# A change to a kernel

A Trainium2 kernel in raw Bass. Each change is traced through the code before it is run; then its result is given, and at the end why.

## The inputs

From the reference program:

~~~python
D_MODEL = 1024
BATCH = 1
SEQ = 2048
DEPTH = 1
HEAD_DIM = 64
MIX_WIDTH = D_MODEL
RWKV_WIDTH = MIX_WIDTH // 2
ATTN_WIDTH = MIX_WIDTH - RWKV_WIDTH
RWKV_HEADS = RWKV_WIDTH // HEAD_DIM
ATTN_Q_HEADS = ATTN_WIDTH // HEAD_DIM
ATTN_KV_HEADS = 2
ATTN_GROUP = ATTN_Q_HEADS // ATTN_KV_HEADS
DECAY_LORA = 64
ICLR_LORA = 64
GATE_LORA = 128
N_DIRS = 2
WINDOW = 128
BLOCK = 128
REL_BUCKETS = 32
REL_MAX_DIST = 128
D_FF = ((8 * D_MODEL // 3 + 127) // 128) * 128
CONV_WIDTH = 3
NORM_EPS = 1e-6
LNX_EPS = 64e-5
RWKV_SPLITS = [RWKV_WIDTH, 2 * RWKV_WIDTH, 3 * RWKV_WIDTH,
               3 * RWKV_WIDTH + DECAY_LORA, 3 * RWKV_WIDTH + DECAY_LORA + ICLR_LORA]
RWKV_COLS = 3 * RWKV_WIDTH + DECAY_LORA + ICLR_LORA + GATE_LORA
KV_COLS = ATTN_KV_HEADS * HEAD_DIM
ATTN_COLS = ATTN_WIDTH + 2 * KV_COLS
N_IN = RWKV_COLS + ATTN_COLS
kernel_name = "hybrid_rwkv7_swa_convglu_encoder"
_drawn_inputs = setup_inputs
def setup_inputs(seed: int = 0) -> dict:
    key = jax.random.key(seed)
    ks = jax.random.split(key, 26)
    L, C = DEPTH, RWKV_WIDTH
    nrm = lambda k, shape, s: jax.random.normal(k, shape, jnp.float32) * s
    return {
        "x": nrm(ks[0], (BATCH, SEQ, D_MODEL), 1.0),
        "g_mix": 1.0 + nrm(ks[1], (L, D_MODEL), 0.02),
        "w_in": nrm(ks[2], (L, D_MODEL, N_IN), D_MODEL ** -0.5),
        "mu_prev": jax.random.uniform(ks[3], (L, RWKV_COLS), jnp.float32, 0.0, 0.5),
        "mu_next": jax.random.uniform(ks[4], (L, RWKV_COLS), jnp.float32, 0.0, 0.5),
        "w0": jax.random.uniform(ks[5], (L, N_DIRS, C), jnp.float32, -6.5, -1.0),
        "w2": nrm(ks[6], (L, N_DIRS, DECAY_LORA, C), 0.1),
        "a0": nrm(ks[7], (L, N_DIRS, C), 0.3),
        "a2": nrm(ks[8], (L, N_DIRS, ICLR_LORA, C), 0.5 * ICLR_LORA ** -0.5),
        "g2": nrm(ks[9], (L, GATE_LORA, C), GATE_LORA ** -0.5),
        "k_k": 0.85 + nrm(ks[10], (L, C), 0.05),
        "k_a": 1.0 + nrm(ks[11], (L, C), 0.05),
        "r_k": nrm(ks[12], (L, RWKV_HEADS, HEAD_DIM), 0.1),
        "lnx_w": 1.0 + nrm(ks[13], (L, C), 0.02),
        "lnx_b": nrm(ks[14], (L, C), 0.01),
        "q_gain": 1.0 + nrm(ks[15], (L, HEAD_DIM), 0.02),
        "k_gain": 1.0 + nrm(ks[16], (L, HEAD_DIM), 0.02),
        "rel_bias": nrm(ks[17], (REL_BUCKETS, ATTN_Q_HEADS), 0.3),
        "sink": nrm(ks[18], (L, ATTN_Q_HEADS), 0.5),
        "w_out": nrm(ks[19], (L, MIX_WIDTH, D_MODEL), MIX_WIDTH ** -0.5),
        "g_ffn": 1.0 + nrm(ks[20], (L, D_MODEL), 0.02),
        "w_up": nrm(ks[21], (L, D_MODEL, 2 * D_FF), D_MODEL ** -0.5),
        "conv_w": nrm(ks[22], (L, CONV_WIDTH, 2 * D_FF), CONV_WIDTH ** -0.5),
        "conv_b": nrm(ks[23], (L, 2 * D_FF), 0.01),
        "w_down": nrm(ks[24], (L, D_FF, D_MODEL), D_FF ** -0.5),
    }
def setup_inputs(seed=0):
    import zlib
    import numpy as np
    out = dict(_drawn_inputs(seed))
    spreads = {}
    factors = {'g_mix': 3.504,
     'w2': 4.276,
     'lnx_w': 28.062,
     'lnx_b': 60.821,
     'q_gain': 8.0,
     'k_gain': 8.0,
     'rel_bias': 7.87,
     'sink': 8.0,
     'g_ffn': 12.647,
     'conv_b': 24.917}
    for name, (base, spread) in spreads.items():
        noise = np.random.default_rng([zlib.crc32(name.encode()), seed]).standard_normal(out[name].shape)
        drawn = base * np.exp(spread * noise) if base else spread * noise
        out[name] = __import__('jax').numpy.asarray(drawn.astype(out[name].dtype))
    for name, factor in factors.items():
        out[name] = (out[name] * factor).astype(out[name].dtype)
    return out
~~~

## The kernel

This version passes the check below. Parts that the changes do not touch are left out, as marked.

~~~python
from contextlib import ExitStack
import numpy as np
import concourse.bass as bass
from concourse import mybir
ALU = mybir.AluOpType
ACT = mybir.ActivationFunctionType
AX_X = mybir.AxisListType.X
F32 = mybir.dt.float32
F32R = mybir.dt.float32r
P = 128
T = 2048
DM = 1024
# ... lines 13 to 188 left out
def attn_project_block(nc, K):
    with ExitStack() as ctx:
# ... lines 191 to 206 left out
        with nc.Block() as block:
# ... lines 208 to 214 left out
            def _(pe):
                def sums(g):
# ... lines 217 to 228 left out
                for m in range(QK + 1):
                    for n in range(TN):
# ... lines 231 to 243 left out
                        if 1 <= g <= VG:
                            sums(g - 1)
# ... lines 246 to 1164 left out
                        tt(H[d][:, :, :], H[d][:, :, :],
                           dec_live[d][:, :].unsqueeze(2).to_broadcast([P, RU, P]), ALU.mult).then_inc(
                            S["h2"][d], 1)
                def prep0(c):
                    for f in (prep_scan, prep_scaled):
                        for d in range(2):
                            f(c, d)
                chunks(dve, prep0, main)
        end_phase(nc, {(n, d): s[d] for n, s in S.items() for d in range(2)} | {"i": init})
def finish_rwkv_block(nc, K):
    STEPS = TN * RU
    with ExitStack() as ctx:
        sb = lambda n, s: ctx.enter_context(nc.sbuf_tensor("finish_" + n, s, F32))
        ps = lambda n, s: ctx.enter_context(nc.psum_tensor("finish_" + n, s, F32))
        S = semaphores(nc, ctx, "finish", [
            "mean", "square_mean", "dot", "gate", "centred", "norm0", "key3", "bonus", "with_bonus", "done",
            "squared", "log", "inv", "norm1", "key1", "key0", "key2", "attn_in", "w_in", "rkv_in0",
            "rkv_in1", "rest"])
        rkv = sb("rkv", [P, 2, NT // L, 3 * RU, L])
        icl = sb("icl", [P, 2, 2, NT // L, RU, L])
        g2 = sb("g2", [P, RW])
        yc, sq, inv, z, key, bonus = (sb(n, [P, 2, NT]) for n in ("yc", "sq", "inv", "z", "key", "bonus"))
        rest = sb("rest", [P, RU])
        p_mean, p_var, p_dot, p_gate = (ps(n, [P, 2, NT]) for n in ("p_mean", "p_var", "p_dot", "p_gate"))
        by_chunk = lambda ap: ap.rearrange("p (c t) -> p c t", t=L)
        def done(eng, name, g):
            if g >= 0:
                eng.wait_ge(S[name], g + 1)
        def steps(eng, *stages):
            for g in range(STEPS + len(stages) - 1):
                for lag, stage in reversed(list(enumerate(stages))):
                    if 0 <= g - lag < STEPS:
                        step = g - lag
                        n, u = step // RU, step % RU
                        stage(step, step % 2, n, n % 2, u)
        def stepsA(eng, *stages):
            for g in range(STEPS + len(stages) - 1):
                for lag, stage in enumerate(stages):
                    if 0 <= g - lag < STEPS:
                        step = g - lag
                        n, u = step // RU, step % RU
                        stage(step, step % 2, n, n % 2, u)
        toks = lambda n: slice(n * NT, (n + 1) * NT)
        loaded = lambda eng, n: eng.wait_ge(S[f"rkv_in{n % 2}"], 48 * (n // 2 + 1))
        with nc.Block() as block:
            @block.sync
            def _(sp):
                for n in range(TN):
                    at = slice(n * (NT // L), (n + 1) * (NT // L))
                    for name in ("bonus", "key3", "key2", "key0"):
                        done(sp, name, (n - 1) * RU - 1)
                    sp.dma_start(rkv[:, n % 2].rearrange("p c m t -> p c (m t)"),
                                 K.rkv.rearrange("c p m t -> p c (m t)")[:, at, :]).then_inc(
                        S[f"rkv_in{n % 2}"], 16)
                    for d in range(2):
                        g = GATES.index(f"iclr{d}") * RU * L
                        sp.dma_start(icl[:, n % 2, d].rearrange("p c m t -> p c (m t)"),
                                     K.gates.rearrange("c p m t -> p c (m t)")[:, at, g:g + RU * L]).then_inc(
                            S[f"rkv_in{n % 2}"], 16)
                    if n == 0:
                        sp.dma_start(g2[:, :], K.d["g2"]).then_inc(S["w_in"], 16)
                sp.dma_start(K.attn[:, :, :], K.attn_out).then_inc(S["attn_in"], 16)
                sp.wait_ge(S["attn_in"], 16)
            @block.tensor
            def _(pe):
                ones = K.const("heads_ones")
                def mean(g, b, n, nb, u):
                    done(pe, "centred", g - 2)
                    pe.matmul(p_mean[:, b], ones, K.y[:, u, toks(n)], start=True, stop=True).then_inc(
                        S["mean"], 1)
                def sums(g, b, n, nb, u):
                    done(pe, "squared", g)
                    done(pe, "log", g - 2)
                    pe.matmul(p_var[:, b], ones, sq[:, b], start=True, stop=True).then_inc(
                        S["square_mean"], 1)
                    done(pe, "key3", g)
                    done(pe, "bonus", g - 2)
                    pe.matmul(p_dot[:, b], ones, key[:, b], start=True, stop=True).then_inc(S["dot"], 1)
                    if g == 0:
                        pe.wait_ge(S["w_in"], 16)
# ... lines 1245 to 1251 stand in the diff
                act.wait_ge(S["rest"], 1)
                def key_and_square(g, b, n, nb, u):
                    done(act, "key0", g)
                    nc.scalar.activation(key[:, b], key[:, b], ACT.Identity, scale=K.vec("k_a", u),
                                         bias=rest[:, u:u + 1]).then_inc(S["key1"], 1)
                    done(act, "centred", g)
                    done(act, "square_mean", g - 2)
                    nc.scalar.activation(sq[:, b], yc[:, b], ACT.Square).then_inc(S["squared"], 1)
                def inverse_root(g, b, n, nb, u):
                    done(act, "square_mean", g)
                    done(act, "norm0", g - 2)
                    nc.scalar.activation(inv[:, b], p_var[:, b], ACT.Ln, scale=1.0 / HD,
                                         bias=K.vec("ln_eps")).then_inc(S["log"], 1)
                    done(act, "log", g)
                    nc.scalar.activation(inv[:, b], inv[:, b], ACT.Exp, scale=-0.5).then_inc(S["inv"], 1)
                def affine(g, b, n, nb, u):
# ... lines 1268 to 1274 stand in the diff
                def iclr_sum(g, b, n, nb, u):
                    loaded(pool, n)
                    done(pool, "dot", g - 2)
                    tt(by_chunk(key[:, b]), icl[:, nb, 0, :, u, :], icl[:, nb, 1, :, u, :],
                       ALU.add).then_inc(S["key0"], 1)
                def times_k(g, b, n, nb, u):
                    done(pool, "key1", g)
                    tt(by_chunk(key[:, b]), by_chunk(key[:, b]), rkv[:, nb, :, RU + u, :],
                       ALU.mult).then_inc(S["key2"], 1)
                stepsA(pool, iclr_sum, times_k)
            @block.vector
            def _(dve):
                nc.vector.tensor_scalar(rest[:, :], K.vec("k_a"), -2.0, 2.0, ALU.mult, ALU.add).then_inc(
                    S["rest"], 1)
                tt = nc.vector.tensor_tensor
                stt = nc.vector.scalar_tensor_tensor
                def centre(g, b, n, nb, u):
                    done(dve, "mean", g)
                    done(dve, "squared", g - 2)
                    done(dve, "norm0", g - 2)
                    stt(out=yc[:, b], in0=p_mean[:, b], scalar=-1.0 / HD, in1=K.y[:, u, toks(n)],
                        op0=ALU.mult, op1=ALU.add).then_inc(S["centred"], 1)
                def key_and_norm(g, b, n, nb, u):
                    done(dve, "key2", g)
                    stt(out=by_chunk(key[:, b]), in0=by_chunk(key[:, b]), scalar=K.vec("r_k", u),
                        in1=rkv[:, nb, :, u, :], op0=ALU.mult, op1=ALU.mult).then_inc(S["key3"], 1)
                    done(dve, "inv", g)
                    done(dve, "with_bonus", g - 2)
                    done(dve, "done", g - 2)
                    tt(z[:, b], yc[:, b], inv[:, b], ALU.mult).then_inc(S["norm0"], 1)
                def bonus_and_gate(g, b, n, nb, u):
                    done(dve, "dot", g)
                    tt(by_chunk(bonus[:, b]), by_chunk(p_dot[:, b]), rkv[:, nb, :, 2 * RU + u, :],
                       ALU.mult).then_inc(S["bonus"], 1)
                    done(dve, "bonus", g)
                    done(dve, "norm1", g)
                    tt(z[:, b], z[:, b], bonus[:, b], ALU.add).then_inc(S["with_bonus"], 1)
                    done(dve, "with_bonus", g)
                    done(dve, "gate", g)
                    tt(K.y[:, u, toks(n)], z[:, b], p_gate[:, b], ALU.mult).then_inc(S["done"], 1)
                steps(dve, centre, key_and_norm, bonus_and_gate)
        end_phase(nc, S)
def out_project_block(nc, K):
    MP = KD // 2
    with ExitStack() as ctx:
        sb = lambda n, s, t=F32: ctx.enter_context(nc.sbuf_tensor("out_" + n, s, t))
        S = semaphores(nc, ctx, "out", ["w_in0", "w_in1", "x_in", "w_hi", "w_lo", "mix_hi", "mix_lo",
                                        "summed", "added", "saved"])
        w = sb("w", [P, 2, 2, KD, P])
        w_hi = sb("w_hi", [P, 2, 2, P], F32R)
        w_lo = sb("w_lo", [P, 2, 2, P], F32R)
        mix_hi = sb("mix_hi", [P, 2, T], F32R)
        mix_lo = sb("mix_lo", [P, 2, T], F32R)
        xt = sb("xt", [P, 2, T])
        p_o = ctx.enter_context(nc.psum_tensor("out_p", [P, 2, TN, NT], F32))
        mix = lambda k: K.y[:, k] if k < RU else K.attn[:, k - RU]
        steps = [(mp, k) for mp in range(MP) for k in range(KD)]
        with nc.Block() as block:
            @block.sync
            def _(sp):
                def save(mp):
                    for i in range(2):
                        sp.wait_ge(S["added"], (2 * mp + i + 1) * TN)
                        sp.dma_start(K.x2_dram[2 * mp + i], K.x2[:, 2 * mp + i]).then_inc(S["saved"], 16)
                for mp in range(MP):
                    if mp >= 2:
                        sp.wait_ge(S["w_lo"], (mp - 1) * KD)
                    for i in range(2):
                        sp.dma_start(w[:, mp % 2, i], K.d["w_out"][2 * mp + i]).then_inc(
                            S[f"w_in{mp % 2}"], 16)
                    if mp >= 1:
                        save(mp - 1)
                    sp.dma_start(xt[:, :, :], K.d["xT"][:, 2 * mp:2 * mp + 2, :]).then_inc(S["x_in"], 16)
                save(MP - 1)
                sp.wait_ge(S["saved"], 16 * KD)
            @block.tensor
            def _(pe):
                for g, (mp, k) in enumerate(steps):
                    b = g % 2
                    pe.wait_ge(S["w_lo"], g + 1)
                    pe.wait_ge(S["mix_lo"], g + 1)
                    for i in range(2):
                        for n in range(TN):
                            if k == 0 and mp >= 1:
                                pe.wait_ge(S["added"], ((mp - 1) * 2 + i) * TN + n + 1)
                            toks = slice(n * NT, (n + 1) * NT)
                            product(pe, p_o[:, i, n], w_hi[:, b, i], w_lo[:, b, i], mix_hi[:, b, toks],
                                    mix_lo[:, b, toks], k == 0, k == KD - 1).then_inc(S["summed"], 1)
            SUMS = 2 * TN
            @block.scalar
            def _(act):
                for g, (mp, k) in enumerate(steps):
                    b = g % 2
# ... lines 1368 to 1373 left out
            def _(dve):
                def split(g):
                    mp, k = steps[g]
# ... lines 1377 to 1384 left out
                for g, (mp, k) in enumerate(steps):
                    if g + 1 < len(steps):
# ... lines 1387 to 1745 left out
~~~

## The check

Each version is built for the chip and then run in the instruction-level simulator with its race detector on. The run must end, and the outputs must be finite and agree with the reference within bounds. A version can fail by a data race, a semaphore race, a deadlock, NaN or inf, wrong values, a read of memory that it has not written, or a refusal by the build. The simulator fills memory that was never written with NaN and refuses most reads of bytes that still belong to an earlier tile. The race detector takes semaphore waits and drains, with what follows from them, as order. Queue order serves between TensorE's matmuls and transposes, except in the row-tile case below; on another engine it does not order a compute instruction's write after an earlier compute instruction's read, whatever the distance. It also counts as data races, when nothing orders them, two engines on one PSUM bank and 32-partition quadrant, reads included; two matmuls from different row tiles of one tiling mode into one bank and quadrant; and two Pool instructions in which different Q7 cores both read or both write the same 16 partitions, the cores being counted from each operand's start partition. A wait on an engine's compute instruction covers its earlier compute instructions. Most reads of SBUF or PSUM bytes last written under another tensor's name are refused, padding included.

## Change 1, to the kernel above

~~~diff
--- before.py
+++ after.py
@@ -1245,7 +1245,7 @@
                     done(pe, "done", g - 2)
                     pe.matmul(p_gate[:, b], g2[:, u * P:(u + 1) * P], K.xg[:, toks(n)], start=True,
                               stop=True).then_inc(S["gate"], 1)
-                stepsA(pe, mean, sums)
+                steps(pe, mean, sums)
             @block.scalar
             def _(act):
                 act.preload_act_table_set("natural_log_exp_and_others")
@@ -1268,7 +1268,7 @@
                     done(act, "norm0", g)
                     nc.scalar.activation(z[:, b], z[:, b], ACT.Identity, scale=K.vec("lnx_w", u),
                                          bias=K.vec("lnx_b", u)).then_inc(S["norm1"], 1)
-                steps(act, key_and_square, inverse_root, affine)
+                stepsA(act, key_and_square, inverse_root, affine)
             @block.gpsimd
             def _(pool):
                 tt = nc.gpsimd.tensor_tensor
~~~

### Trace

1. Hunk one, tensor queue: `stepsA(pe, mean, sums)` becomes `steps(pe, mean, sums)`. It touches `p_mean`, `p_var`, `p_dot`, `p_gate` and the order of `mean`, `square_mean`, `dot`, `gate`. Hunk two, scalar queue: `steps(act, key_and_square, inverse_root, affine)` becomes `stepsA(...)`. It touches `key`, `sq`, `inv`, `z` and the order of `key1`, `squared`, `log`, `inv`, `norm1`. No shape, allocation or wait value changes.

2. The helpers. `steps` walks `reversed(list(enumerate(stages)))`, so in trip g the largest lag comes first. `stepsA` walks lag 0 first. `done(eng, name, g)` waits for `g + 1` and is skipped for negative g.

3. New tensor order: trip 0 is mean(0); trip 1 is sums(0), mean(1); trip 2 is sums(1), mean(2); the last trip, STEPS, is sums(STEPS-1). The old order had mean(g) ahead of sums(g-1).

4. Does sums(g-1) ahead of mean(g) close a cycle by itself? sums(0) waits `squared` 1 and `key3` 1, and later `w_in` 16. The vector queue emits key3(0) in trip 1 as the first half of `key_and_norm`(0), ahead of centre(1), which needs `mean` 2. key3(0) needs only `key2` 1, hence `key1` 1 and `key0` 1. None of these needs mean(1). For a middle trip, g = 5, sums(4) waits `squared` 5, `key3` 5, and `log`, `bonus` and `done` at 3. `bonus` and `done` at 3 belong to bonus_and_gate(2), issued in vector trip 4. These precede centre(5), so this hunk adds no cycle on the vector side.

5. Tensor memory: mean(g) overwrites `p_mean[:, b]` behind `done(pe, "centred", g - 2)`, the reader from two steps earlier. sums(g) overwrites `p_var` behind `log` g-2, `p_dot` behind `bonus` g-2, and `p_gate` behind `done` g-2. Those waits stay with their matmuls, so the swap removes no protection.

6. New scalar order: trip 0 is key_and_square(0); trip 1 is key_and_square(1), inverse_root(0); trip 2 is key_and_square(2), inverse_root(1), affine(0). The old trip 1 ran inverse_root(0) before key_and_square(1).

7. Vector order is unchanged: trip 0 is centre(0); trip 1 is key_and_norm(0), centre(1); trip 2 is bonus_and_gate(0), key_and_norm(1), centre(2).

8. Can scalar trip 1 finish? key_and_square(1) first does `done(act, "key0", 1)`, a wait for 2. Pool's `stepsA` issues iclr_sum(0), iclr_sum(1), whose `dot` g-2 waits are skipped, so `key0` reaches 2 and `key1` reaches 2. Next stands `done(act, "centred", g)` with g = 1, a wait for `centred` 2.

9. Who raises `centred` to 2? Only centre(1) in vector trip 1, behind key_and_norm(0). That stage passes `key2` 1, posts `key3` 1, then meets `done(dve, "inv", g)` with g = 0, a wait for `inv` 1. `inv` is incremented only by the Exp in inverse_root(0), which now sits behind key_and_square(1) on the scalar queue. The Trainium skill describes the ScalarE and VectorE queues as strict FIFO, so neither can pass its blocked head.

10. Can other engines release it? Tensor runs mean(0). With `squared` 1 and `key3` 1 it runs sums(0), posting `square_mean` 1 and `dot` 1, then mean(1), as its `centred` wait is skipped for g = 1. `mean` is 2, but centre(1) has not been reached. Pool runs times_k(0) after `key1` 1, then goes on with iclr_sum(2) once `dot` is 1. Neither engine increments `centred` or `inv`. The cycle is scalar waits `centred` 2, vector waits `inv` 1; no timing avoids it.

11. Could something fail before the stall? Step 0 has its order: the Square reads `yc` after `centred` 1, the `key` activation follows `key0` 1, and times_k(0) follows `key1` 1. key3(0) follows `key2` 1, and the dot matmul follows `key3` 1. Slot 1 of `key` is separate from slot 0. iclr_sum(2) reuses slot 0 behind `dot` 1, which follows the chain of its users. No race or unwritten read appears in these printed lines.

12. Weighing: the tensor swap holds up. The scalar swap makes a two-queue wait cycle in trip 1, certain on every schedule and reached before any later reuse could matter. The forecast is a hang with `centred` at 1 and `inv` at 0.

Verdict before the run: it deadlocks (chance of passing: 2 in 100).

### Result

The version deadlocked.

~~~text
DeadlockException: Deadlock detected!
simulate(): machine quiescent with 30 timeline(s) still parked — deadlock:
  core 0 I-5843: parked on SemWait { wait: SyncWait { sync_type: semaphore, id: 107, ant_name: Some("finish_bonus"), wait_mode: sem_ge_imm, wait_value: Some(4), wait_reg: None }, receive_overhead_ns: 0 }
  core 0 I-5868: parked on SemWait { wait: SyncWait { sync_type: semaphore, id: 110, ant_name: Some("finish_squared"), wait_mode: sem_ge_imm, wait_value: Some(2), wait_reg: None }, receive_overhead_ns: 29 }
  core 0 I-6023: parked on SemWait { wait: SyncWait { sync_type: semaphore, id: 104, ant_name: Some("finish_centred"), wait_mode: sem_ge_imm, wait_value: Some(2), wait_reg: None }, receive_overhead_ns: 8 }
[cut]
~~~

## Trying a fix

Steps 8 to 10 found this cycle. I-6023, `finish_centred` 2, is scalar key_and_square(1); I-5868, `finish_squared` 2, is tensor sums(1); I-5843, `finish_bonus` 4, is the sync load for n = 2. Vector's `inv` 1 lies likely in the cut. Only the scalar line is at fault.

~~~diff
--- before.py
+++ after.py
@@ -1269,5 +1269,5 @@
                     nc.scalar.activation(z[:, b], z[:, b], ACT.Identity, scale=K.vec("lnx_w", u),
                                          bias=K.vec("lnx_b", u)).then_inc(S["norm1"], 1)
-                stepsA(act, key_and_square, inverse_root, affine)
+                steps(act, key_and_square, inverse_root, affine)
             @block.gpsimd
             def _(pool):
~~~

inverse_root(g-1) again precedes key_and_square(g), so `inv` g releases the vector queue and centre(g) follows. The tensor `steps` stays: sums(g-1) needs `squared` g and `key3` g, both posted without mean(g), and its reuse waits name older steps. Each matmul keeps its own guard, so no new race is expected. The remaining risk is a fault of the tensor order that the deadlock hid; the recount finds none. Chance of passing: 95 in 100.

The patched version passed the check.

The run confirms that the tensor order `steps(pe, mean, sums)` passes beside the original scalar, Pool and vector orders; the patched version was not run on a chip. The patch cures the wait cycle and adds no waits. It gives up the scalar half of the change, where key_and_square would run ahead of the older stages. No other printed place needs mending.

## Why change 1 failed

The deciding rule is the code's waits together with in-order queues. The Trainium skill's TensorE page gives ScalarE and VectorE strict FIFO queues, so an instruction cannot pass a blocked one ahead of it.

Before the change, the scalar `steps` order protected these lines. It put the older step's inverse_root ahead of the newer step's key_and_square, so the vector queue was released before the scalar queue waited on it. A chip would hang too, though no chip run shows it.

The trace in hindsight. Steps 8 and 9 decided it, and they hold. Recounting the first trips of all four compute queues gives the same stall as the trace.

The wait for `finish_squared` 2 supports step 10: the tensor queue had passed sums(0) and mean(1) and was held at sums(1). The patched version keeps `steps(pe, mean, sums)` and the Pool's `stepsA`, and it passed, which supports the clearance of the tensor swap in steps 4 and 5. The statement in step 11 that nothing fails before the stall agrees with a deadlock being reported. The finding of the cycle did not lean on left-out lines.

To carry over. When the stage order within a software-pipelined queue is swapped, check whether the newer step's stage, now first, waits on another queue that is itself held until this queue's older-step stage has run. Test each queue's swap separately, since here the tensor swap was harmless and the scalar one hung.
